# A change to a kernel

A Trainium2 kernel in raw Bass. Each change is traced through the code before it is run; then its result is given, and at the end why.

## The inputs

From the reference program:

~~~python
D_MODEL = 1024
BATCH = 1
SEQ = 128
DEPTH = 2
DEC_BATCH = 1
DEC_SEQ = 128
PAST_LEN = 128
F32 = jnp.float32
GRID_W = 64
HEAD_DIM = 64
HEADS_PER_GROUP = D_MODEL // (4 * HEAD_DIM)
MIX_WIDTH = 4 * HEADS_PER_GROUP * HEAD_DIM
WIN_HEADS = HEADS_PER_GROUP
WIN_KV_HEADS = WIN_HEADS // 2
WINDOW = 128
BLOCK = 128
DIFF_HEADS = HEADS_PER_GROUP
DIFF_HALF = HEAD_DIM // 2
MLA_HEADS = HEADS_PER_GROUP
MLA_Q_RANK = 3 * D_MODEL // 16
MLA_KV_RANK = D_MODEL // 8
MLA_NOPE = HEAD_DIM
MLA_ROPE = HEAD_DIM // 2
MLA_VDIM = HEAD_DIM
NA_HEADS = HEADS_PER_GROUP
NA_ROWS = 8
NA_COLS = 16
D_FF = ((8 * D_MODEL // 3 + 127) // 128) * 128
N_EXPERTS = 8
TOP_K = 2
D_FF_EXPERT = 7 * D_MODEL // 2
ROPE_THETA = 10000.0
EPS = 1e-6
NEG_INF = -1e30
DENSE_KEY_LIMIT = 2048
Q_BLOCK = 128
IN_WIDTH = sum(IN_SIZES)
kernel_name = 'hybrid_diffusion_parallel_heads_step'
~~~

The reference program's inputs, by name, type and shape:

~~~text
x_prompt: float32 [1, 128, 1024]
x_sample: float32 [1, 128, 1024]
cache_win_k: float32 [1, 2, 2, 128, 64]
cache_win_v: float32 [1, 2, 2, 128, 64]
cache_diff_k: float32 [1, 2, 4, 128, 64]
cache_diff_v: float32 [1, 2, 4, 128, 64]
cache_mla_ckv: float32 [1, 2, 128, 128]
cache_mla_kpe: float32 [1, 2, 128, 32]
cache_na_k: float32 [1, 2, 4, 128, 64]
cache_na_v: float32 [1, 2, 4, 128, 64]
c: float32 [1, 1024]
c_ctx: float32 [1024]
w_ada: float32 [2, 1024, 6144]
b_ada: float32 [2, 6144]
norm_mix_pre: float32 [2, 1024]
norm_mix_post: float32 [2, 1024]
norm_ffn_pre: float32 [2, 1024]
norm_ffn_post: float32 [2, 1024]
w_in: float32 [2, 1024, 2400]
w_o: float32 [2, 1024, 1024]
win_sink: float32 [2, 4]
diff_lq1: float32 [2, 32]
diff_lk1: float32 [2, 32]
diff_lq2: float32 [2, 32]
diff_lk2: float32 [2, 32]
diff_subln: float32 [2, 64]
mla_q_norm: float32 [2, 192]
mla_kv_norm: float32 [2, 128]
mla_wuq: float32 [2, 192, 384]
mla_wukv: float32 [2, 128, 512]
na_rpb: float32 [2, 4, 15, 31]
ffn_w_gate: float32 [1, 1024, 2816]
ffn_w_up: float32 [1, 1024, 2816]
ffn_w_down: float32 [1, 2816, 1024]
moe_router: float32 [1, 1024, 8]
moe_w_gate: float32 [1, 8, 1024, 3584]
moe_w_up: float32 [1, 8, 1024, 3584]
moe_w_down: float32 [1, 8, 3584, 1024]
~~~

## The kernel

This version passes the check below. Parts that the changes do not touch are left out, as marked.

~~~python
import math
from contextlib import ExitStack
import numpy as np
import concourse.bass as bass
from concourse import mybir
F32 = mybir.dt.float32
F32R = mybir.dt.float32r
I32 = mybir.dt.int32
ALU = mybir.AluOpType
ACT = mybir.ActivationFunctionType
AX = mybir.AxisListType.X
P = 128
# ... lines 13 to 29 left out
NWIN = IN_W // WIN_N
NFF = FF // 256
# ... lines 32 to 63 left out
        (i[:, None] % GRID_W + i[None, :] % GRID_W == GRID_W - 1)
    qc, kc = i[:, None] % GRID_W, i[None, :] % GRID_W
    start = np.clip(qc - NA_COLS // 2, 0, GRID_W - NA_COLS)
    c[:, C_MASK:C_MASK + P] = np.where((kc >= start) & (kc < start + NA_COLS), 0.0, -1e30)
    for width, cc, sc in ((64, C_COS64, C_SIN64), (32, C_COS32, C_SIN32)):
        h = width // 2
        inv = np.float32(10000.0) ** (-np.arange(0, h, 2, dtype=np.float32) / np.float32(h))
        for half, pos in ((0, i // GRID_W), (1, i % GRID_W)):
            ang = pos.astype(np.float32)[:, None] * inv[None, :]
            o = half * h
            c[:, cc + o:cc + o + h] = np.concatenate([np.cos(ang), np.cos(ang)], 1)
            c[:, sc + o:sc + o + h] = np.concatenate([-np.sin(ang), np.sin(ang)], 1)
    c[:, C_REV8:C_REV8 + 8] = 8 - np.arange(8)
    for i in range(4):
        c[i::CG, C_SEL + i] = 1.0
    c[:, C_NEGH] = -0.5
    c[:, C_TOK:C_DUM + 1] = np.arange(P)[:, None] + np.array([1, P + 1, 2 * P + 1])
    return c
def stream():
    units = []
    ffn = [("ffn", 0, n) for n in range(3 * NFF)]
    def ada(l, *ns):
        return [("ada", l, n) for n in ns]
    for l in range(DEPTH):
        win = [("win", l, n) for n in range(2 * NWIN)]
        wo = [("wo", l, n) for n in range(4)]
# ... lines 90 to 102 stand in the diff
SPLIT = [u for u in STREAM if u[0] != "ada"]
AT = {u: r for r, u in enumerate(STREAM)}
# ... lines 105 to 111 stand in the diff
ITEM_COLS = [{2: (0, 2), 6: (0, 3)}, {0: (1, 2), 2: (1, 3)}]
def section_of(l, n):
    if l == 0 and n < 8:
        return (0, 1 - n // 2 % 2), 1 - n // 4, n in (4, 6), n in (1, 3)
    return (l, n // 4), n // 2 % 2, n % 4 == 0, n % 4 == 3
def section_end(l, k):
    return ada_end(0, 3 - 2 * k) if l == 0 and k < 2 else ada_end(l, 4 * k + 3)
def row_bank(m):
    return ROW_BANK.get(SECTIONS[m], 7)
def slot(c):
    if c < 9:
        return (c + 2) % 3
    if c == 9:
        return 0
    if c == FFN_U + 1:
        return 3
    if c <= FFN_U:
        return c % 3
    return (c + 2) % 3 if c < win_u(1, NWIN) else -c % 3
def prev_in_slot(c):
    for p in range(c - 1, c - 7, -1):
        if p >= 0 and slot(p) == slot(c):
            return p
    return None
def raw_of(c):
    return AT[SPLIT[c]] if c < MOE_U else c - MOE_U + MOE_R
def ada_end(l, n):
    return ADA.index(("ada", l, n)) + 1
def win_u(l, j):
    return SPLIT.index(("win", l, 0)) + 2 * j
def win_c(l, j, h):
    return SPLIT.index(("win", l, 2 * j + h))
def half_count(q, h):
    return 2 * h + q + 1 if q < 2 else 2 * q + h + 1
def wo_u(l, j):
    return SPLIT.index(("wo", l, 0)) + 2 * j
def y0_count(l, which, j=0):
    return 3 if which else 3 * l + j + 1
def y1_end(l, which, j=0):
    return FFN_U + 3 * NFF if which else wo_u(l, j) + 2
# ... lines 152 to 155 left out
def program(nc, ins, outs):
# ... lines 157 to 160 left out
    with ExitStack() as ctx:
        def sb(name, shape, dt=F32):
            return ctx.enter_context(nc.sbuf_tensor(name, shape, dt))
        def sem(name):
            return ctx.enter_context(nc.semaphore(name))
# ... lines 166 to 244 left out
        ps = ctx.enter_context(nc.psum_tensor("ps", [P, 8, 512], F32))
# ... lines 246 to 256 left out
        col_T = sem("col_T")
        qz_zero, cond_silu, init_T, init_cols = sem("qz_zero"), sem("cond_silu"), sem("init_T"), sem("init_cols")
        ada_used, row_evac, mod_ready = sem("ada_unit_used"), sem("row_evac"), sem("mod_ready")
# ... lines 260 to 289 left out
        def row_ps(m):
            return ps[:, row_bank(m), :]
        def col_ps(l, k):
            return ps[:, COL_BANK.get((l, k), 1), 0:16]
# ... lines 294 to 328 left out
        def prep_bank(s, step):
            return PREP_BANK[s].get(step, 6)
        def prep_evac_wait(engine, l, s, step):
            t = 0 if (s, step) in FIRST_BY[0] + LATER_BY[0] else 1
            order = FIRST_BY[t] + LATER_BY[t]
            engine.wait_ge(prep_evac[t], len(order) * l + order.index((s, step)) + 1)
# ... lines 335 to 362 left out
        def width(u):
            return 4 * WIN_N if u < MOE_U and SPLIT[u][0] == "win" else UNIT
# ... lines 365 to 372 left out
        block = ctx.enter_context(nc.Block())
        @block.sync
        def _(sp):
            def slot_free(r):
# ... lines 377 to 381 left out
                elif before[0] == "ada":
                    sp.wait_ge(ada_used, ada_end(*before[1:]))
                else:
                    sp.wait_ge(lo_done, SPLIT.index(before) + 1)
# ... lines 386 to 397 left out
            def load(r):
                what, l, n = STREAM[r]
                if what == "ada":
                    rows4(r, w_ada[l], 512 * (n % 2), 512, 512 * (n // 2))
                elif what == "win":
# ... lines 403 to 426 left out
            def moe_pass(p):
# ... lines 428 to 430 left out
                def expert(e, first):
# ... lines 432 to 438 left out
                    def block(j, first):
                        for k, w in ((0, mwg), (2, mwu)):
                            for h in range(2):
                                c = b + 4 + k + h
                                if first:
                                    slot_free(raw_of(c))
                                else:
                                    free(7 * e + (j - 1), c)
                                moe_gu(raw_of(c) % NRAW, w, e, j, h)
                        for h in range(2):
                            c = b + 8 + h
                            if first:
                                slot_free(raw_of(c))
                            else:
                                free(7 * e + (j - 1), c)
                            moe_d(raw_of(c) % NRAW, e, j - 1, h)
                    if first:
                        block(1, True)
                    with sp.Fori(2 if first else 1, NJ) as j:
                        block(j, False)
# ... lines 459 to 475 left out
        @block.gpsimd
# ... lines 477 to 638 left out
        @block.scalar
        def _(act):
# ... lines 641 to 659 left out
            def rows(l, k):
                m = SECTIONS.index((l, k))
                if m >= 2:
                    act.wait_ge(col_T, m - 1)
                act.wait_ge(ada_used, section_end(l, k))
                act.activation(mrow[:, m % 2, :], row_ps(m), ACT.Copy).then_inc(row_evac, 1)
# ... lines 666 to 678 left out
            def norm_h(l, which, s):
# ... lines 680 to 682 left out
                act.wait_ge(mod_ready, SECTIONS.index((l, 3 * which + (0 if which == 0 else 1))) + 1)
# ... lines 684 to 698 left out
            def prep(l, s, step):
                act.wait_ge(prep_mm[s], np_(s) * l + PREP[s].index(step) + 1)
# ... lines 701 to 736 left out
                    src, dst = ps[:, 2 + 2 * s:4 + 2 * s, :], junk.rearrange("p (a b) -> p a b", a=2)
                else:
                    src, dst = acc[s], junk
                act.activation(dst, src, ACT.Square, accum_out=stat[:, 24 + 3 * q:25 + 3 * q]).then_inc(psq, 1)
            def gate_cols(l, which, b):
                n = 2 * l + which
                act.wait_ge(g_T, n + 1)
                if n:
                    act.wait_ge(g_out, 16 * n)
                act.activation(g_cols[:, :, :], ps[0:KT, b, 0:2 * P].rearrange("t (s c) -> t s c", s=2), ACT.Copy).then_inc(g_evac, 1)
            def ffn():
                def silu(gu_end):
                    act.wait_ge(used, gu_end)
                    act.activation(sil.rearrange("p (s n) -> p s n", s=2), ps[:, 6:8, 0:256], ACT.Silu).then_inc(f_sil, 1)
                def h_round(f):
                    act.wait_ge(f_T, f + 1)
                    act.activation(h_hi[:, :], ps[:, 0, :], ACT.Copy).then_inc(f_hi, 1)
                def block(t, c, f, begun=False):
                    if not begun:
                        hi(t, c)
                    hi(t, c + 1)
                    h_round(f)
                    if f == 1:
                        gate_cols(0, 1, 1)
                    hi(t, c + 2)
                    silu(6 * t + c + 2)
# ... lines 763 to 774 stand in the diff
                split_to(MOE_U + 1)
                for s in range(2):
                    act.wait_ge(r_rowT, s + 1)
                    act.activation(hrow[s].rearrange("p (a b) -> p a b", a=2), ps[:, 4 * s:4 * s + 2, :], ACT.Copy).then_inc(r_row, 1)
                    if s == 0:
                        split_to(MOE_U + 2)
                act.wait_ge(r_diff, 1)
                act.activation(rt[:, 11, 8:10], rt[:, 11, 6:8], ACT.Exp).then_inc(r_exp, 1)
                act.activation(rt[:, 9, 0:1], rt[:, 11, 6:7], ACT.Copy).then_inc(m_sil, 1)
                gate_cols(1, 1, 6)
            def gathered_hi(n):
                for h in range(2):
                    act.wait_ge(m_gath, 2 * n + (h + 1))
                    act.activation(x_hi[:, 0, 512 * h:512 * h + 512], ps[:, 4 + h, :], ACT.Copy).then_inc(m_xhi, 1)
            def moe(p):
                b = MOE_U + 42 * NE * p
                def silu(gu_end):
                    act.wait_ge(used, gu_end)
                    act.activation(sil, ps[:, 6, :], ACT.Silu).then_inc(m_sil, 1)
                def h_round(n):
                    act.wait_ge(m_T, n + 1)
                    act.activation(h_hi[:, :], ps[:, 0, :], ACT.Copy).then_inc(m_hi, 1)
                def y_round(e, last=False):
                    if last and not p:
                        act.wait_ge(m_rows, 48 + 16 * (NE - 1))
                        for q in range(2):
                            if q == 0:
# ... lines 802 to 856 left out
                    split_to(MOE_U + 3)
                expert(0, True)
                with act.Fori(1, NE if p else NE - 1) as e:
                    expert(e, False)
                if not p:
                    expert(NE - 1, False, last=True)
                y_round(NE - 1, last=True)
            for l in range(DEPTH):
                if l == 0:
                    for s in range(2):
                        norm_sq(0, 0, s)
                    for s in range(2):
                        norm_scale(0, 0, s)
                    rows(0, 1)
                    split_to(1)
                    for s in range(2):
                        keep_T(s)
                        norm_hi(0, 0, s, (0,))
                    split_to(2)
                    rows(0, 0)
                    split_to(4)
                    act.wait_ge(nkeep, 2)
                    for s in range(2):
                        norm_h(0, 0, s)
                        norm_hi(0, 0, s, (1,))
                else:
# ... lines 883 to 888 stand in the diff
                    norm_hi(1, 0, 0)
                    norm_scale(1, 0, 1)
                    norm_h(1, 0, 1)
                    norm_hi(1, 0, 1)
                    rows(1, 2)
                    act.wait_ge(out_ctx[0], NOUT)
                def c_sq(s):
                    act.wait_ge(win_evac[s], NWIN * l + NWIN - 1)
                    o, r = 192 * s, 48 + 6 * (2 * l + s)
                    act.activation(xn[:, 0, o:o + QR], proj[s][:, CQ:CQ + QR], ACT.Square, accum_out=stat[:, r:r + 1])
                    act.activation(otmp[:, 128 * s:128 * s + P], proj[s][:, CKV:CKV + P], ACT.Square,
                                   accum_out=stat[:, r + 1:r + 2]).then_inc(csq, 1)
                for j in range(NWIN):
                    split_to(min(win_u(l, j) + 3, win_u(l, NWIN)) if l else (6, 7, 8, 9, 10)[j])
                    if j == NWIN - 1:
                        c_sq(1)
                    act.wait_ge(win_mm0, NWIN * l + j + 1)
                    for dst, src in proj_copies(0, j):
                        last = act.activation(dst, src, ACT.Copy)
                    last.then_inc(win_evac[0], 1)
                    if j == NWIN - 2:
                        c_sq(0)
                        act.activation(kp4[0].rearrange("p (h d) -> p h d", h=4),
                                       proj[0][:, KPE:KPE + 32].unsqueeze(1).to_broadcast([P, 4, 32]), ACT.Copy).then_inc(kp4_ready[0], 1)
                    split_to(min(win_u(l, j) + 4, win_u(l, NWIN)) if l else (6, 7, 8, 10, 10)[j])
                split_to(wo_u(l, 0) + 1)
# ... lines 915 to 919 left out
                rows(l, 2 + l)
                exps(l, 1)
                for i in range(10):
# ... lines 923 to 926 left out
                    if l == 0 and i == 3:
                        rows(0, 3)
# ... lines 929 to 931 left out
                if l == 0:
                    rows(0, 4)
                for s in range(2):
                    act.wait_ge(oT, 2 * l + s + 1)
                    act.activation(x_hi[:, s, :].rearrange("p (a b) -> p a b", a=2), o_T(s), ACT.Copy).then_inc(o_hi, 1)
                    if l and s == 0:
                        rows(1, 4)
                post_half(l, 0, 0)
                split_to(wo_u(l, 0) + 4)
                post_half(l, 1, 0)
                act.wait_ge(out_ctx[l], NOUT)
                if l == 0:
                    split_to(wo_u(l, 2) + 2)
                post_half(l, 0, 1)
                norm_sq(l, 1, 0)
                if l:
                    post_half(l, 1, 1)
                norm_scale(l, 1, 0)
                if l == 0:
                    post_half(l, 1, 1)
                if l:
                    norm_sq(l, 1, 1)
                norm_h(l, 1, 0)
                if l == 0:
                    norm_hi(l, 1, 0)
                    norm_sq(l, 1, 1)
                norm_scale(l, 1, 1)
                rows(l, 5)
# ... lines 960 to 965 stand in the diff
            moe(0)
            act.wait_ge(r_ready, 1)
            n = act.value_load(flag[0:1, 0:1], min_val=0, max_val=2 * P)
            with act.If(n > CAP):
                moe(1)
            act.wait_ge(m_done, 1)
            for s in range(2):
                post_sq(1, 1, s)
        @block.vector
        def _(dve):
            steps, split = [0], [0]
            def link(i):
                steps[0] += 1
                i.then_inc(dve_step, 1)
                dve.wait_ge(dve_step, steps[0])
            def lo(t, c):
                dve.wait_ge(hi_done, 6 * t + (c + 1))
                if prev_in_slot(c) is not None:
                    dve.wait_ge(used, 6 * t + prev_in_slot(c) + 1)
                n = slice(0, width(c))
                dve.tensor_sub(split_lo(c, n), raw[:, raw_of(c) % NRAW, n], split_hi(c, n)).then_inc(lo_done, 1)
            def split_to(end):
                for u in range(split[0], end):
                    lo(0, u)
                split[0] = max(split[0], end)
            def b2(v, n):
# ... lines 992 to 1003 left out
            def section(l, k):
                sections[0] += 1
                assert SECTIONS[sections[0] - 1] == (l, k)
                dve.wait_ge(col_T, sections[0])
                src = col_ps(l, k).rearrange("p (t i s) -> p i t s", i=2, s=2)
                def col(v):
                    return v.rearrange("p (i t) -> p i t", i=2).unsqueeze(3).to_broadcast([P, 2, 4, 2])
                def two(v):
                    return v.rearrange("p (i t) s -> p i t s", i=2)
                if l == 0 and k < 2:
                    n = slice(4 - 4 * k, 8 - 4 * k)
                    dve.tensor_tensor(mod[:, 0, 0, n, :], src[:, 1], b2(bcol[:, 0, 0, n], 2), ALU.add)
                    link(dve.tensor_tensor(mtmp[:, n, :], src[:, 0], b2(bcol[:, 0, 1, n], 2), ALU.add))
                    dve.scalar_tensor_tensor(out=mod[:, 0, 1, n, :], in0=mtmp[:, n, :], scalar=1.0, in1=b2(gcol[:, 0, 0, n], 2),
                                             op0=ALU.add, op1=ALU.mult).then_inc(mod_ready, 1)
                elif k % 3 == 0:
                    dve.tensor_tensor(two(mod[:, l, k, :, :]), src, col(bcol[:, l, k, :]), ALU.add).then_inc(mod_ready, 1)
                else:
                    link(dve.tensor_tensor(two(mtmp[:, :, :]), src, col(bcol[:, l, k, :]), ALU.add))
                    g = gcol[:, {1: 0, 2: 1, 4: 2, 5: 3}[k], l, :]
                    dve.scalar_tensor_tensor(out=mod[:, l, k, :, :], in0=mtmp[:, :, :], scalar=1.0 if k % 3 == 1 else 0.0,
                                             in1=b2(g, 2), op0=ALU.add, op1=ALU.mult).then_inc(mod_ready, 1)
                dve.wait_ge(mod_ready, sections[0])
# ... lines 1027 to 1055 left out
            def prep(l, step):
                b = prep_bank(1, step)
                dve.wait_ge(prep_mm[1], np_(1) * l + PREP[1].index(step) + 1)
# ... lines 1059 to 1161 left out
                y = ps[:, 2 + 2 * s:4 + 2 * s, :] if q < 6 else acc[s].rearrange("p (a b) -> p a b", a=2)
                if j is None:
                    link(dve.tensor_mul(g, y, g))
                else:
                    link(dve.tensor_mul(g[:, j, :], y[:, j, :], g[:, j, :]))
            def residual(l, which, s):
                q = 4 * l + 2 * which + s
                dve.wait_ge(prs, q + 1)
                dve.scalar_tensor_tensor(out=x[:, s, :], in0=xn[:, s, :], scalar=stat[:, 26 + 3 * q:27 + 3 * q], in1=x[:, s, :],
                                         op0=ALU.mult, op1=ALU.add).then_inc(x_upd, 1)
            def ffn():
                def hidden(f):
                    dve.wait_ge(f_sil, f + 1)
                    dve.tensor_mul(hid.rearrange("p (s n) -> p s n", s=2), ps[:, 6:8, 256:512],
                                   sil.rearrange("p (s n) -> p s n", s=2)).then_inc(f_h, 1)
                def h_rest(f):
                    dve.wait_ge(f_hi, f + 1)
                    dve.tensor_sub(h_lo[:, :], ps[:, 0, :], h_hi[:, :]).then_inc(f_lo, 1)
                def block(t, c, f, begun=False, middle=None):
                    if not begun:
                        lo(t, c)
                    lo(t, c + 1)
                    h_rest(f)
                    if middle is not None:
                        section(*middle)
                    lo(t, c + 2)
# ... lines 1188 to 1199 stand in the diff
                col = [rt[:, 11, 2 * i:2 * i + 2] for i in range(8)]
                logit, eq, sel1, sel2, rest, mask, wt, tmp = R
                m1, t, m2, dm, ex, g1, g2, mx = col
                rev = cst[:, C_REV8:C_REV8 + 8].unsqueeze(1).to_broadcast([P, 2, NE])
                def first_max(sel, v, m):
                    link(dve.tensor_reduce(m, v, AX, ALU.max))
                    link(dve.tensor_tensor(eq, v, b2(m, NE), ALU.is_equal))
                    link(dve.tensor_tensor(eq, eq, rev, ALU.mult))
                    link(dve.tensor_reduce(t, eq, AX, ALU.max))
                    link(dve.tensor_tensor(sel, eq, b2(t, NE), ALU.is_equal))
                dve.wait_ge(r_mm, 1)
                link(dve.tensor_copy(logit, ps[:, 2, 0:16].rearrange("p (s e) -> p s e", s=2)))
                first_max(sel1, logit, m1)
                link(dve.scalar_tensor_tensor(out=rest, in0=sel1, scalar=-3.0e38, in1=logit, op0=ALU.mult, op1=ALU.add))
                first_max(sel2, rest, m2)
                dve.tensor_sub(dm, m2, m1)
                dve.tensor_add(mask, sel1, sel2).then_inc(r_diff, 1)
                dve.wait_ge(m_h, 1)
                dve.wait_ge(r_pos, 1)
                for s in range(2):
                    last = dve.scalar_tensor_tensor(out=tmp[:, s, :], in0=ps[:, 3, 8 * s:8 * s + 8], scalar=1.0,
                                                    in1=mask[:, s, :], op0=ALU.add, op1=ALU.mult)
                link(last)
                link(dve.tensor_scalar(pos[:, 0, :, 0:NE], tmp, 1.0, None, ALU.subtract))
                picks_of(0, 1).then_inc(m_pick, 1)
                dve.tensor_scalar(pos[:, 1, :, 0:NE], tmp, 1.0 + CAP, None, ALU.subtract)
# ... lines 1226 to 1329 left out
                if p:
                    picks(0)
                    gathered_lo(8)
                expert(0, True)
                with dve.Fori(1, NE if p else NE - 1) as e:
                    expert(e, False)
                if not p:
                    expert(NE - 1, False, last=True)
                y_rest(NE - 1)
                accumulate(NE - 1)
            for l in range(DEPTH):
                lam_init = 0.8 - 0.6 * math.exp(-0.3 * l)
                if l == 0:
                    init_columns()
                    section(0, 1)
                    for s in range(2):
                        norm_h(0, 0, s)
                        norm_lo(0, 0, s, (0,))
                        split_to(s + 1)
                    split_to(3)
                    section(0, 0)
                    split_to(4)
                    for s in range(2):
                        norm_lo(0, 0, s, (1,))
                else:
                    gated(0, 1, 0)
                    residual(0, 1, 0)
# ... lines 1357 to 1362 stand in the diff
                for j in range(NWIN):
                    split_to(min(win_u(l, j) + 4, win_u(l, NWIN)) if l else (6, 7, 8, 10, 10)[j])
                    if j == NWIN - 1:
                        split_to(wo_u(l, 0) + 1)
                    dve.wait_ge(used, win_c(l, j, 1) + 1)
                    for dst, src in proj_copies(1, j):
                        last = dve.tensor_copy(dst, src)
                    last.then_inc(win_evac[1], 1)
                    if j == 1:
                        dve.wait_ge(in_tables, 16)
                        dve.wait_ge(win_evac[1], NWIN * l + 2)
                        link(rope(proj[1][:, QA:QA + 384], 6, 64))
                    if j == 2:
                        dve.wait_ge(win_evac[1], NWIN * l + 3)
                        link(rope(proj[1][:, QB:QB + 512], 16, 32))
                    if j == 3:
                        dve.wait_ge(win_evac[1], NWIN * l + 4)
                        link(rope(proj[1][:, KPE:KPE + 32], 1, 32))
                        dve.wait_ge(in_layer[l], N_LAYER)
                        dve.tensor_copy(kp4[2].rearrange("p (h d) -> p h d", h=4),
                                        kcache[:, K_KPE:K_KPE + 32].unsqueeze(1).to_broadcast([P, 4, 32])).then_inc(kp4_ready[1], 1)
                        dve.tensor_copy(kp4[1].rearrange("p (h d) -> p h d", h=4),
                                        proj[1][:, KPE:KPE + 32].unsqueeze(1).to_broadcast([P, 4, 32])).then_inc(roped, 1)
                        for s in range(2):
                            dve.wait_ge(crs, 2 * l + s + 1)
                            r = 48 + 6 * (2 * l + s)
                            for o, n, g, c in ((CQ, QR, R_QN, 4), (CKV, P, R_KVN, 5)):
# ... lines 1390 to 1409 left out
                for i in range(10):
# ... lines 1411 to 1417 left out
                    if i in ITEM_COLS[l]:
                        section(*ITEM_COLS[l][i])
# ... lines 1420 to 1435 left out
                section(l, 4)
# ... lines 1437 to 1453 left out
                if l == 0:
                    norm_lo(l, 1, 1)
                    split_to(FFN_U + 3)
                    ffn()
            section(1, 5)
# ... lines 1459 to 1470 left out
        @block.tensor
        def _(pe):
# ... lines 1473 to 1482 left out
            def products_of(s, c, tiles, ready=None):
                if s == 0:
                    pe.wait_ge(hi_done, c + 1)
                for i, (out, xh, xl, w, start, stop) in enumerate(tiles):
                    if ready is not None and 2 * i % len(tiles) == 0:
                        ready(2 * i // len(tiles))
                    pe.matmul(out, xh, split_hi(c, w), start=start, stop=False, skip_group_check=True)
                    last = pe.matmul(out, xl, split_hi(c, w), start=False, stop=False, skip_group_check=True)
                if s:
                    last.then_inc(hi_used, 1)
                else:
                    pe.wait_ge(lo_done, c + 1)
                for out, xh, xl, w, start, stop in tiles:
                    last = pe.matmul(out, xh, split_lo(c, w), start=False, stop=stop, skip_group_check=True)
                if s:
                    last.then_inc(used, 1)
                return last
            def xcols(s, k):
                return x_hi[:, s, P * k:P * k + P], x_lo[:, s, P * k:P * k + P]
            pe.wait_ge(in_cst, 16)
            pe.wait_ge(cond_silu, 1)
            pe.transpose(ps[:, 6, 0:16], rows_s, ident(16)).then_inc(cond_T, 1)
            def ada(l, n):
                at, i, first, last_of = section_of(l, n)
                r, h, m = AT["ada", l, n], n % 2, SECTIONS.index(at)
                if first:
# ... lines 1509 to 1516 stand in the diff
                                     raw[:, r % NRAW, 512 * kt:512 * kt + 512], start=first, stop=last_of)
                last.then_inc(ada_used, 1)
            def columns(l, k):
                m = SECTIONS.index((l, k))
                pe.wait_ge(row_evac, m + 1)
                if m:
                    pe.wait_ge(mod_ready, m)
                for kt in range(4):
                    last = pe.matmul(col_ps(l, k)[:, 4 * kt:4 * kt + 4], mrow[:, m % 2, P * kt:P * kt + P],
                                     cst[:, C_SEL:C_SEL + 4], start=True, stop=True)
                last.then_inc(col_T, 1)
            def cols(k, n):
                return slice(n * k, n * k + n)
            def norm_T(l, which, s):
                q = 4 * l + 2 * which + s
                for k in range(KT):
                    if k % 4 == 0:
                        pe.wait_ge(nxn, 2 * q + k // 4 + 1)
                    last = pe.transpose(ps[:, T_bank(l, which, s) + k // 4, cols(k % 4, P)], xn[:, s, cols(k, P)], ident())
                    if k % 4 == 3:
                        last.then_inc(nT, 1)
            def norm_ready(l, which, s, h):
                q = 4 * l + 2 * which + s
                pe.wait_ge(nhi, half_count(q, h))
                pe.wait_ge(nlo, half_count(q, h))
            def gate_cols(l, which, b):
                k = 3 * which + 2
                pe.wait_ge(mod_ready, SECTIONS.index((l, k)) + 1)
# ... lines 1545 to 1617 left out
            def item_scores(l, i):
# ... lines 1619 to 1626 left out
                def rows(n):
                    return slice(64 * (n // 2), 64 * (n // 2) + 64) if s else slice(0, P)
                for group in ((0, 2), (1, 3)) if s else ((0,), (1,), (2,), (3,)):
                    for n in group:
# ... lines 1631 to 1633 left out
                        last = pe.matmul(v[:, n, :], qz[rows(n), QZ[it], s, m, :], keys[s][rows(n), k:k + nk], start=True, stop=it != "C")
                    if it == "C":
                        k = nk * KEYS["rope"]
                        for n in group:
                            last = pe.matmul(v[:, n, :], qz[rows(n), QZ["rope"], s, n, :], keys[s][rows(n), k:k + nk], start=False, stop=True)
                last.then_inc(scores, 1)
            def item_T(l, i):
# ... lines 1641 to 1648 left out
                if i - 1 in ITEM_COLS[l]:
                    pe.wait_ge(mod_ready, SECTIONS.index(ITEM_COLS[l][i - 1]) + 1)
# ... lines 1651 to 1677 left out
            def attention(l):
                pe.wait_ge(win_evac[1], NWIN * l + 3)
                def some(n):
                    ada(l, n + 4 * l)
# ... lines 1682 to 1702 left out
                for i in range(10):
# ... lines 1704 to 1708 left out
                    if i in ITEM_ADA[l]:
                        ada(l, ITEM_ADA[l][i])
                    if i in ITEM_COLS[l]:
                        columns(*ITEM_COLS[l][i])
# ... lines 1713 to 1715 left out
                    item_out(l, i)
            def out_T(l, s):
                pe.wait_ge(o_ready, 2 * l + s + 1)
                pe.wait_ge(o_evac, 10 * l + 9 + s)
                for k in range(KT):
                    last = pe.transpose(o_T(s)[:, k // 4, cols(k % 4, P)], xn[:, s, cols(k, P)], ident())
                last.then_inc(oT, 1)
            def out_projection(l):
                out_T(l, 0)
                for n in OUT_ADA[l]:
                    ada(l, n)
                for j in range(2):
                    for s in range(2):
                        if j == 0:
                            pe.wait_ge(o_hi, 2 * l + s + 1)
                            pe.wait_ge(o_lo, 2 * l + s + 1)
                        for h in range(2):
                            last = products_of(s, wo_u(l, j) + h, [(ps[:, 2 + 2 * s + j, :], *xcols(s, 4 * h + k), cols(k, 512),
                                                                    h == 0 and k == 0, h == 1 and k == 3) for k in range(4)])
                            if j == s == h == 0:
                                out_T(l, 1)
                        if s == 0:
                            last.then_inc(y_mm0, 1)
                        if j == s == 0:
                            pe.wait_ge(g_evac, 2 * l + 1)
                            columns(l, 4)
# ... lines 1742 to 1750 stand in the diff
                                    for s in range(2) for k in range(KT)])
                def hidden_T(f):
                    pe.wait_ge(f_h, f + 1)
                    for s in range(2):
                        for r in range(2):
                            last = pe.transpose(ps[:, 0, cols(2 * s + r, P)], hid[:, 256 * s + P * r:256 * s + P * r + P], ident())
                    last.then_inc(f_T, 1)
                def down(t, c, f, first=False, final=False):
                    pe.wait_ge(f_hi, f + 1)
                    pe.wait_ge(f_lo, f + 1)
                    products(t, c, [(ps[:, 2 + 2 * s + n, :], h_hi[:, 256 * s + P * r:256 * s + P * r + P],
                                     h_lo[:, 256 * s + P * r:256 * s + P * r + P], slice(1024 * r + 512 * n, 1024 * r + 512 * n + 512),
                                     first and r == 0, final and r == 1)
                                    for s in range(2) for r in range(2) for n in range(2)])
                def block(c, f):
                    pe.wait_ge(f_h, f + 1)
                    gate_up(0, c, 0)
                    hidden_T(f)
                    if f == 0:
# ... lines 1770 to 1786 stand in the diff
                    for up in range(2):
                        products_of(s, FFN_U + up,
                                    [(ps[:, 6 + s, 256 * up:256 * up + 256], *xcols(s, k), cols(k, 256), k == 0, k == KT - 1)
                                     for k in range(KT)], None if up else lambda h: norm_ready(0, 1, s, h))
                        if s == up == 0:
                            norm_T(0, 1, 1)
                for f in range(NFF - 1):
# ... lines 1794 to 1800 stand in the diff
                    last = products_of(s, c, [(ps[:, 2 + 2 * s + n, :], h_hi[:, 256 * s + P * r:256 * s + P * r + P],
                                               h_lo[:, 256 * s + P * r:256 * s + P * r + P],
                                               slice(1024 * r + 512 * n, 1024 * r + 512 * n + 512), False, r == 1)
                                              for r in range(2) for n in range(2)])
                    if s == 0:
                        last.then_inc(y_mm0, 1)
            def route():
                pe.wait_ge(in_rtr, 16)
                for s in range(2):
                    for h in range(2):
                        pe.wait_ge(nh[h], 6 + s + 1)
                    for k in range(KT):
                        last = pe.matmul(ps[:, 2, cols(s, NE)], hT[s][:, cols(k, P)], rtr[:, k, :], start=k == 0, stop=k == KT - 1)
                    if s:
                        last.then_inc(r_mm, 1)
                    else:
                        norm_T(1, 1, 1)
                        columns(1, 5)
                    for k in range(KT):
                        last = pe.transpose(ps[:, 4 * s + k // 4, cols(k % 4, P)], hT[s][:, cols(k, P)], ident())
                    last.then_inc(r_rowT, 1)
                gate_cols(1, 1, 6)
                pe.wait_ge(r_diff, 1)
                up, one = cst[:, C_UP:C_UP + P], cst[:, C_ONE:C_ONE + P]
                mask = [rt[:, 5, cols(s, NE)] for s in range(2)]
                for n, pair in enumerate(((up, None), (one, up), (one, one))):
                    for s, m in enumerate(pair):
# ... lines 1828 to 1959 left out
                if p == 0:
                    pe.wait_ge(r_row, 2)
                else:
                    pe.wait_ge(m_acc, 2)
                gather(0)
                if p == 0:
                    pe.wait_ge(g_evac, 4)
                expert(0, True)
                with pe.Fori(1, NE if p else NE - 1) as e:
                    expert(e, False)
                if not p:
                    expert(NE - 1, False, last=True)
                    combine_last()
                else:
                    combine(NE - 1)
            for l in range(DEPTH):
                if l == 0:
                    pe.wait_ge(cond_ready, 1)
                    ada(0, 4)
                    ada(0, 5)
                    pe.wait_ge(in_g, 80)
                    pe.transpose(ps[:, 2, 0:64], rows_g, ident(64))
                    pe.transpose(ps[:, 2, 128:224], rows_b, ident(96)).then_inc(init_T, 1)
                    ada(0, 0)
                    ada(0, 1)
                    for s in range(2):
# ... lines 1986 to 1994 stand in the diff
                    if l and j == 2 and h == s == 0:
                        pe.wait_ge(row_evac, SECTIONS.index((1, 2)) + 1)
                    if j == 0:
                        norm_ready(l, 0, s, h)
                    if l == h == 0 and s and j in (1, 2):
                        pe.wait_ge(nkeep, j)
                    last = products_of(s, win_c(l, j, h), [(ps[:, 2 + 2 * (j % 3) + s, 0:WIN_N], *xcols(s, 4 * h + k), cols(k, WIN_N),
                                                            h == 0 and k == 0, h == 1 and k == 3) for k in range(4)])
                    if s == 0 and h:
                        last.then_inc(win_mm0, 1)
                if l == 0:
                    for j in range(3):
                        for s in range(2):
                            w_in_unit(j, 0, s)
                            for n in {(0, 1): (6, 7), (1, 0): (2, 3)}.get((j, s), ()):
                                ada(0, n)
                            if j == s == 1:
                                columns(0, 0)
                    for j in range(3):
                        for s in range(2):
                            w_in_unit(j, 1, s)
                for j in range(0 if l else 3, NWIN):
                    for s in range(2):
                        for h in range(2):
                            w_in_unit(j, h, s)
                            if l and j == s == h == 0:
                                norm_T(1, 0, 1)
# ... lines 2022 to 2053 left out
~~~

## The check

Each version is built for the chip and then run in the instruction-level simulator with its race detector on. The run must end, and the outputs must be finite and agree with the reference within bounds. A version can fail by a data race, a semaphore race, a deadlock, NaN or inf, wrong values, a read of memory that it has not written, or a refusal by the build. The simulator fills memory that was never written with NaN and refuses most reads of bytes that still belong to an earlier tile. The race detector takes semaphore waits and drains, with what follows from them, as order. Queue order serves between TensorE's matmuls and transposes, except in the row-tile case below; on another engine it does not order a compute instruction's write after an earlier compute instruction's read, whatever the distance. It also counts as data races, when nothing orders them, two engines on one PSUM bank and 32-partition quadrant, reads included; two matmuls from different row tiles of one tiling mode into one bank and quadrant; and two Pool instructions in which different Q7 cores both read or both write the same 16 partitions, the cores being counted from each operand's start partition. A wait on an engine's compute instruction covers its earlier compute instructions. Most reads of SBUF or PSUM bytes last written under another tensor's name are refused, padding included.

## Change 1, to the kernel above

~~~diff
--- before.py
+++ after.py
@@ -90,13 +90,13 @@
         if l == 0:
             units += ada(0, 4, 5, 0, 1) + win[0:1] + ada(0, 6, 7) + win[2:3] + ada(0, 2, 3) + win[4:5] + win[1:6:2] + win[6:] + ada(0, 8, 9, 10, 11)
         else:
-            units += win[:2] + ada(1, 8, 9, 10, 11) + win[2:]
+            units += win[:2] + ada(1, 2, 3, 8, 9, 10, 11) + win[2:]
         if l:
             units += ada(1, 12, 13, 14, 15) + wo[:2] + ada(1, 16) + wo[2:3] + ada(1, 17) + wo[3:] + ada(1, 18, 19, 20, 21, 22, 23)
         else:
             units += wo[:1] + ada(0, 12, 13, 14, 15, 16, 17, 18) + wo[1:2] + ada(0, 19, 20, 21) + wo[2:]
-            units += ffn[:2] + ada(0, 22, 23) + ffn[2:23] + ada(1, 4, 5) + ffn[23:26] + ada(1, 6, 7) + ffn[26:29]
-            units += ada(1, 0, 1) + ffn[29:31] + ada(1, 2, 3) + ffn[31:]
+            units += ffn[:2] + ada(0, 22, 23) + ada(1, 4, 5, 6, 7) + ffn[2:29]
+            units += ada(1, 0, 1) + ffn[29:]
     return units
 STREAM = stream()
 ADA = [u for u in STREAM if u[0] == "ada"]
@@ -105,7 +105,7 @@
 FFN_U = SPLIT.index(("ffn", 0, 0))
 MOE_R, MOE_U = len(STREAM), len(SPLIT)
 SECTIONS = [(l, k) for l in range(DEPTH) for k in (1, 0, 2, 3, 4, 5)]
-ROW_BANK = {(0, 1): 0, (0, 0): 0, (1, 1): 1, (1, 0): 1}
+ROW_BANK = {(0, 1): 0, (0, 0): 0, (1, 1): 2, (1, 0): 1}
 COL_BANK = {(0, 1): 1, (0, 0): 1, (0, 4): 6, (1, 4): 6, (1, 5): 7}
 ITEM_ADA = [{0: 12, 1: 13, 2: 14, 3: 15, 4: 16, 5: 17, 8: 18, 9: 19}, {8: 16, 9: 17}]
 OUT_ADA = [(20, 21), (18, 19)]
@@ -763,12 +763,9 @@
                 silu(FFN_U + 2)
                 for f in range(NFF - 1):
                     block(0, FFN_U + 2 + 3 * f, f, begun=f == 0)
-                    if f == 7:
-                        rows(1, 1)
                 split[0] = FFN_U + 2 + 3 * (NFF - 1)
                 split_to(FFN_U + 3 * NFF)
                 split_to(win_u(1, 0) + 1)
-                rows(1, 0)
                 h_round(NFF - 1)
                 split_to(win_u(1, 0) + 2)
             def route():
@@ -883,6 +880,7 @@
                     for s in range(2):
                         post_sq(0, 1, s)
                     norm_sq(1, 0, 0)
+                    rows(1, 0)
                     norm_scale(1, 0, 0)
                     norm_sq(1, 0, 1)
                     norm_h(1, 0, 0)
@@ -960,6 +958,7 @@
                 norm_h(l, 1, 1)
                 if l == 0:
                     norm_hi(l, 1, 1)
+                    rows(1, 1)
                     split_to(FFN_U + 3)
                     ffn()
             route()
@@ -1188,12 +1187,11 @@
                     hidden(f + 1)
                 hidden(0)
                 for f in range(NFF - 1):
-                    block(0, FFN_U + 2 + 3 * f, f, begun=f == 0, middle={0: (0, 5), 8: (1, 1)}.get(f))
+                    block(0, FFN_U + 2 + 3 * f, f, begun=f == 0, middle={0: (0, 5), 3: (1, 1)}.get(f))
                 split[0] = FFN_U + 2 + 3 * (NFF - 1)
                 split_to(FFN_U + 3 * NFF)
                 split_to(win_u(1, 0) + 1)
                 h_rest(NFF - 1)
-                section(1, 0)
                 split_to(win_u(1, 0) + 2)
             def route():
                 R = [rt[:, i, :].rearrange("p (s e) -> p s e", s=2) for i in range(8)]
@@ -1357,6 +1355,7 @@
                     gated(0, 1, 1)
                     dve.wait_ge(nrs, 5)
                     residual(0, 1, 1)
+                    section(1, 0)
                     for s in range(2):
                         norm_h(1, 0, s)
                         norm_lo(1, 0, s)
@@ -1509,8 +1508,8 @@
                     same = [i for i in range(m) if row_bank(i) == row_bank(m)]
                     if same:
                         pe.wait_ge(row_evac, same[-1] + 1)
-                        if row_bank(m) == 1:
-                            pe.wait_ge(mod_ready, same[-1] + 1)
+                    if row_bank(m) == 1:
+                        pe.wait_ge(mod_ready, m)
                 pe.wait_ge(raw_in[r % NRAW], 16 * (r // NRAW + 1))
                 for kt in range(4):
                     last = pe.matmul(row_ps(m)[CG * kt:CG * kt + CG, :], cond[:, 4 * h + kt, i, :],
@@ -1742,9 +1741,8 @@
                 ada(l, 22 - 2 * l)
                 norm_T(l, 1, 0)
                 ada(l, 23 - 2 * l)
-                if l:
-                    ada(1, 22)
-                    ada(1, 23)
+                for n in (22, 23) if l else (4, 5, 6, 7):
+                    ada(1, n)
             def dense():
                 def gate_up(t, c, up):
                     products(t, c, [(ps[:, 6 + s, 256 * up:256 * up + 256], *xcols(s, k), cols(k, 256), k == 0, k == KT - 1)
@@ -1770,17 +1768,16 @@
                         columns(0, 5)
                     if f == 1:
                         gate_cols(0, 1, 1)
-                    if f == 5:
+                    if f == 3:
                         pe.wait_ge(g_evac, 2)
-                    if f == 8:
                         columns(1, 1)
                     gate_up(0, c + 1, 1)
-                    if f == 9:
-                        ada(1, 2)
-                        ada(1, 3)
+                    if f == 0:
+                        pe.wait_ge(row_evac, SECTIONS.index((1, 1)) + 1)
                     down(0, c + 2, f, first=f == 0)
-                    for n in {6: (4, 5), 7: (6, 7), 8: (0, 1)}.get(f, ()):
-                        ada(1, n)
+                    if f == 8:
+                        ada(1, 0)
+                        ada(1, 1)
                 for s in range(2):
                     if s:
                         pe.wait_ge(row_evac, SECTIONS.index((0, 5)) + 1)
@@ -1794,7 +1791,6 @@
                     block(FFN_U + 2 + 3 * f, f)
                 f, c = NFF - 1, FFN_U + 3 * NFF - 1
                 hidden_T(f)
-                columns(1, 0)
                 pe.wait_ge(f_hi, f + 1)
                 pe.wait_ge(f_lo, f + 1)
                 for s in range(2):
@@ -1986,9 +1982,13 @@
                         norm_T(0, 0, s)
                     columns(0, 1)
                 else:
-                    for n in (8, 9, 10, 11):
+                    for n in (2, 3, 8):
                         ada(1, n)
+                    columns(1, 0)
+                    ada(1, 9)
                     norm_T(1, 0, 0)
+                    ada(1, 10)
+                    ada(1, 11)
                 def w_in_unit(j, h, s):
                     if j >= 3 and h == 0:
                         pe.wait_ge(win_evac[s], NWIN * l + j - 2)
~~~

### Trace

1. The diff, in order.
- `stream()`: ada(1,4..7) move ahead of ffn 2, ada(1,0,1) stay after ffn 28, and ada(1,2,3) go after layer 1's first two win units. This touches the raw ring and the `ADA` counts.
- `ROW_BANK`: row (1,1) moves from bank 1 to bank 2.
- Scalar: `rows(1,1)` moves ahead of `ffn()`. `rows(1,0)` moves between `norm_sq(1,0,0)` and `norm_scale(1,0,0)`.
- Vector: `section(1,1)` moves to f=3. `section(1,0)` moves after `residual(0,1,1)`.
- Tensor `ada`: a bank-1 row now waits for `mod_ready >= m`.
- Tensor: ada(1,4..7) end `out_projection(0)`. `columns(1,1)` moves to f=3, a `row_evac` wait precedes the first `down`, and ada(1,0,1) follow block 8. ada(1,2), (1,3), (1,8), `columns(1,0)` and ada(1,9) precede `norm_T(1,0,0)`.

2. Does Tensor order match `ADA`? The stream gives (0,22),(0,23),(1,4..7),(1,0),(1,1),(1,2),(1,3),(1,8..11). Tensor issues 22, 23, then 4 to 7, then 0 and 1 at f=8, then 2, 3, 8, 9, 10, 11. These are equal, so each `ada_end` count names its own unit.

3. Ring progress. D_FF is 2816, so NFF is 11 with 33 ffn units. Block f=8 has c=FFN_U+26 and ends with ffn 28, and the stream puts ada(1,0) right there. Block 9 starts at ffn 29. ada(1,4..7) wait for their loads only. On Scalar, `split_to(wo_u(0,2)+2)` reaches FFN_U+2, so ffn 0 and 1 have their hi parts early. No cycle shows; NRAW is on an omitted line.

4. Row counters. SECTIONS gives (1,1) m=6, (1,0) m=7 and (1,2) m=8. Scalar runs `rows(0,5)`, `rows(1,1)`, `rows(1,0)`, `rows(1,2)`, in that order. `rows(1,1)` overwrites `mrow` slot 0 after `col_T >= 5`, which is `columns(0,4)`, its previous reader. `rows(1,0)` waits for `col_T >= 6`, which is `columns(0,5)`. Both slots are safe.

5. Can ada(1,4) enter bank 2 while the attention projection's y is still read there? It has no `same` row, so no wait of its own. `norm_T(0,1,0)` precedes it and waits for `nxn`, produced by Scalar from x after the s=0 residual. That residual follows the Vector products reading y in banks 2 and 3, and Scalar's own y reads precede the `nxn` instruction. The old y is finished.

6. When does bank 2 get its next owner? The first `down` has `pe.wait_ge(row_evac, SECTIONS.index((1, 1)) + 1)` in front of it, a wait for 7. Scalar issues `rows(1,1)` before entering `ffn()`, and its input needs ada(1,7), issued before dense. No deadlock and no overwrite. A clash with `norm_T(0,1,s)` depends on `T_bank`, which is omitted.

7. `columns(1,1)` at f=3 writes bank 1. `g_evac >= 2` closes the Scalar read of `gate_cols(0,1,1)`, and `mod_ready >= 6` closes section (0,5). Vector at f=3 runs `lo(c+1)`, `h_rest(3)`, then the section. Tensor issues the columns after `hidden_T(3)` without needing `lo(c+2)`. This progresses. Then ada(1,0) waits for `mod_ready >= 7`, so section (1,1) has left bank 1 at f=8.

8. Does row (1,0) survive from f=8 to layer 1? Units 0 and 1 accumulate in bank 1. Block 9 and the f=10 part after the loop use bank 0 for h and banks 2 to 5 for y, and block 9 also 6 and 7 for gate/up. ada(1,2) and ada(1,3) continue with start false. The written bits of bank 1 stay set, as the Trainium skill's PSUM page requires: among this kernel's matmuls and float32 transposes, only a start clears them. The sum holds.

9. Handshake at layer 1: ada(1,3) makes `rows(1,0)` possible, which gives `row_evac` 8. `columns(1,0)` writes bank 1 columns 0 to 15 and gives `col_T` 8. Vector reads them in `section(1,0)`, after `residual(0,1,1)`. Then `mod_ready` reaches 8 and Scalar's `norm_h(1,0,0)` can go on. No engine waits in a circle.

10. Question: may `norm_T(1,0,0)` write bank 1 while that section reads it? It waits only for `nxn` of s=0. The Scalar order is `norm_sq(1,0,0)`, `rows(1,0)`, `norm_scale(1,0,0)`. So the row's read of bank 1 is ordered before the transposes. Vector's section is not: it follows the s=1 residual, and nothing on the s=0 path waits for it. ada(1,9) is not a first unit and adds no `mod_ready` wait. Before the change, `section(1,0)` stood in Vector's `ffn()`, ahead of `residual(0,1,0)`, so `x_upd` ordered it.

11. Which banks does `norm_T(1,0,0)` take? `T_bank` is omitted; the printed uses narrow it. Bank 7 holds row (1,2) from ada(1,8), so 6 and 7 are out. Banks 4 and 5 hold y of s=1, not necessarily read yet. That leaves 0,1 or 2,3. In `route()`, `norm_T(1,1,1)` is followed at once by transposes into banks 0 and 1 and by `columns(1,5)` into 7, while logits sit in 2, so it most likely uses 4 and 5. For layer 0 the `nkeep` waits at j=1 and j=2 suggest 4+2s. A rule of 4*s outside layer 0's first norm fits everything printed, and it puts `norm_T(1,0,0)` in banks 0 and 1. Banks 2 and 3 also fit, because `norm_ready` protects them before the win products.

12. If it is 0 and 1, k=4..7 write bank 1 over all partitions while Vector reads bank 1, and no semaphore lies between. The Trainium skill's PSUM page calls this a collision by bank and quadrant, whatever the columns. The detector would report it independently of timing.

13. Operands keep their legal forms, and `mod`, `mtmp` and `bcol` are indexed as before, so build and value faults look unlikely. The first likely failure is the unordered pair on bank 1. It is an inference through an omitted function, so a pass stays quite possible; then the riskiest access is that same section read, closed by transposes landing in banks 2 and 3. The forecast leans to the race.

Verdict before the run: it fails with a data race (chance of passing: 47 in 100).

### Result

The version failed with a data race.

~~~text
PsumBankConflict: PSUM bank conflict (core 0): PE WRITE(ps) and the earlier DVE READ(ps) both use PSUM bank 1, partitions 0-31, and nothing orders them: the earlier instruction is DVE instruction #282 and engine PE is only synchronized with DVE instructions through #279.
Prior Instruction I-3129 : DVE TensorTensor wait:S[col_T]>=8 out=[dt.float32@mod_set+96:[[192, 128], [1, 16]]] in=[dt.float32@ps_set+512:[[4096, 128], [2, 2], [4, 4], [1, 2]], dt.float32@bcol_set+48:[[96, 128], [1, 8], [0, 2]]] op=AluOpType.add  update:S[mod_ready]++1
Current Instruction I-6839 :  PE Matmult wait:S[norm_rows]>=10 out=[dt.float32@ps_set+512:[[4096, 128], [1, 128]]] in=[dt.float32@cst_set:[[976, 128], [1, 128]], dt.float32@xn_set+512:[[2048, 128], [1, 128]]] start_tensor_calc=True stop_tensor_calc=True is_transpose=True tile_size=(128, 128) tile_position=(0, 0) 
~~~

## Why change 1 failed

Another version passed the same check. Against the failing version:

~~~diff
--- before.py
+++ after.py
@@ -106,7 +106,7 @@
 MOE_R, MOE_U = len(STREAM), len(SPLIT)
 SECTIONS = [(l, k) for l in range(DEPTH) for k in (1, 0, 2, 3, 4, 5)]
 ROW_BANK = {(0, 1): 0, (0, 0): 0, (1, 1): 2, (1, 0): 1}
-COL_BANK = {(0, 1): 1, (0, 0): 1, (0, 4): 6, (1, 4): 6, (1, 5): 7}
+COL_BANK = {(1, 0): 6, (0, 1): 1, (0, 0): 1, (0, 4): 6, (1, 4): 6, (1, 5): 7}
 ITEM_ADA = [{0: 12, 1: 13, 2: 14, 3: 15, 4: 16, 5: 17, 8: 18, 9: 19}, {8: 16, 9: 17}]
 OUT_ADA = [(20, 21), (18, 19)]
 ITEM_COLS = [{2: (0, 2), 6: (0, 3)}, {0: (1, 2), 2: (1, 3)}]
~~~

The message names DVE's read `wait:S[col_T]>=8` at `ps_set+512`. This is `section(1,0)` reading bank 1, written by `columns(1, 0)` under the default of `COL_BANK.get((l, k), 1)`. The other side is a PE transpose into bank 1, waiting for `S[norm_rows]>=10`. With q=4 and k=4, `2 * q + k // 4 + 1` gives 10, so it is the second half of `norm_T(1, 0, 0)`.

The change put `section(1, 0)` after `residual(0, 1, 1)`. The s=0 normalization needs only the s=0 residual, so its transposes can start before that section. PE is ordered through DVE #279; the read is #282. Before the change the section stood in Vector's `ffn()`, ahead of `residual(0, 1, 0)`. That residual's `x_upd`, likely through Scalar's norm of s=0, covered it.

The added `(1, 0): 6` in `COL_BANK` moves both the columns and the section's read to bank 6. The first transposes no longer touch that bank. The later bank-6 window products, those of j=2, come on Tensor after the `norm_ready` waits of j=0, whose `nlo` follows the section on Vector. That cures the fault.

The rule of two engines on one bank and quadrant is in the check's text, the message and the Trainium skill's PSUM page. A chip would be exposed to a collision, and the section could read transposed data in place of its columns (not run).

The trace in hindsight. The forecast was right. Step 10 decided it: the section "follows the s=1 residual, and nothing on the s=0 path waits for it". Step 12 named the exact pair, k=4..7 writing bank 1 against Vector's read, and the message confirms it. Step 11 rested on the left-out `T_bank`: its guess of banks 0 and 1 is supported by the message for the k=4 write, while its alternative of 2 and 3 is ruled out. Its 4+2s for layer 0 and 4 and 5 for `norm_T(1,1,1)` stay unproved. The ring doubt of step 3 and the `T_bank` doubt of step 6 are settled in the simulator by the passing version, which keeps those lines.

To carry over. When a PSUM read moves later on its engine, check which semaphore the bank's next writer waits for, and whether the increment behind it still comes after that read; a wait on another tile's half of the work may not cover it.
